# A change to a kernel

A Trainium2 kernel in Tile. Each change is traced through the code before it is run; then its result is given, and at the end why.

## The inputs

From the reference program:

~~~python
D_MODEL = 1024
BATCH = 1
SEQ = 128
DEPTH = 2
DEC_BATCH = 1
DEC_SEQ = 512
PAST_LEN = 128
GRID_W = 64
N_EVEN = (DEPTH + 1) // 2
N_ODD = DEPTH // 2
HEAD_DIM = 128
MIX_HALF = D_MODEL // 2
DN_HEADS = MIX_HALF // HEAD_DIM
DN_CHUNK = 64
SHORT_CONV = 3
HY_WIDTH = MIX_HALF
HY_ORDER = 2
HY_BANDS = 16
HY_EMB_DIM = 1 + 2 * HY_BANDS
HY_FFN = 64
HY_DECAY_PCT_SHORT = 0.3
HY_DECAY_PCT_LONG = 1.5
HY_TARGET = 1e-2
C_HEADS = MIX_HALF // HEAD_DIM
C_KV = C_HEADS // 2
D_HEADS = MIX_HALF // HEAD_DIM
D_KV = D_HEADS // 2
WINDOW = 128
Q_BLOCK = 128
ROPE_THETA = 10000.0
D_FF = 2816
FFN_CONV = 3
EPS = 1e-6
NEG_BIG = -1e30
EVEN_IN = 4 * DN_HEADS * HEAD_DIM + 4 * DN_HEADS + 3 * HY_WIDTH
ODD_IN = (C_HEADS + 2 * C_KV + D_HEADS + 2 * D_KV) * HEAD_DIM
F32 = jnp.float32
kernel_name = 'hybrid_diffusion_prefix_step'
~~~

The reference program's inputs, by name, type and shape:

~~~text
x_prompt: float32 [1, 128, 1024]
x_sample: float32 [1, 512, 1024]
state_dn: float32 [1, 1, 2, 4, 128, 128]
cache_k_c: float32 [1, 1, 128, 2, 128]
cache_v_c: float32 [1, 1, 128, 2, 128]
cache_k_d: float32 [1, 1, 128, 2, 128]
cache_v_d: float32 [1, 1, 128, 2, 128]
c: float32 [1, 1024]
c_ctx: float32 [1024]
final_norm: float32 [1024]
w_mod: float32 [2, 1024, 6144]
b_mod: float32 [2, 6144]
norm_mix: float32 [2, 1024]
norm_ffn: float32 [2, 1024]
w_out: float32 [2, 1024, 1024]
ffn_w_up: float32 [2, 1024, 5632]
ffn_conv_w: float32 [2, 3, 2816]
ffn_conv_b: float32 [2, 2816]
ffn_w_down: float32 [2, 2816, 1024]
ev_w_in: float32 [1, 1024, 3600]
dn_conv_w: float32 [1, 3, 1536]
dn_a_log: float32 [1, 2, 4]
dn_dt_bias: float32 [1, 2, 4]
dn_norm: float32 [1, 128]
hy_conv_w: float32 [1, 3, 1536]
hy_conv_b: float32 [1, 1536]
hy_w1: float32 [1, 33, 64]
hy_b1: float32 [1, 64]
hy_freq1: float32 [1, 64]
hy_w2: float32 [1, 64, 64]
hy_b2: float32 [1, 64]
hy_freq2: float32 [1, 64]
hy_w3: float32 [1, 64, 2048]
hy_bias: float32 [1, 2, 512]
od_w_in: float32 [1, 1024, 2048]
c_q_norm: float32 [1, 128]
c_k_norm: float32 [1, 128]
d_sink: float32 [1, 4]
~~~

## The kernel

This version passes the check below. Parts that the changes do not touch are left out, as marked.

~~~python
import math
from contextlib import ExitStack
import numpy as np
import concourse.bass as bass
import concourse.tile as tile
from concourse import mybir
from concourse._compat import with_exitstack
F32 = mybir.dt.float32
F32R = mybir.dt.float32r
BF16 = mybir.dt.bfloat16
AF = mybir.ActivationFunctionType
ALU = mybir.AluOpType
AX = mybir.AxisListType
PSUM = bass.MemoryType.PSUM
DRAM = bass.MemoryType.DRAM
P = 128
D = 1024
KD = 8
LS = 512
LP = 128
NT = 642
PO = 514
COFF = [0, 128, 256, 384, PO]
HALVES = ((0, 384), (384, 642))
CHALVES = ((0, 384, 0, 383), (382, 642, 383, 642))
PARTS = ((0, 512, 0), (PO, NT, 1))
HPARTS = (((0, 384, 0),), ((384, 512, 0), (PO, NT, 1)))
HCHUNKS = ((0, 1, 2), (3, 4))
BLK = [slice(128 * i, 128 * i + 128) for i in range(4)]
DFF = 2816
NF = 22
FGROUPS = ((0, 8), (8, 7), (15, 7))
EPS = 1e-6
SCALE = 128 ** -0.5
R2 = math.sqrt(0.5)
BIG = 1e30
PI_LO = 3.1415925
C1 = 6.28125
C2 = 2.0 * math.pi - C1
FW = 38.0
MAGIC = 12582912.0
RATE = 1.0
PCOL = {}
def _pcols():
    n = 0
    for name, w in (
        ("b_mod", 96), ("norm_mix", 16), ("norm_ffn", 16), ("final_norm", 8),
        ("ffn_conv_w", 2 * 3 * NF), ("ffn_conv_b", 2 * NF), ("dn_conv_w", 36),
        ("hy_conv_w", 36), ("hy_conv_b", 12), ("dn_norm", 1), ("c", 16),
        ("dn_a_log", 8), ("dn_dt_bias", 8), ("d_sink", 4),
        ("hy_b1", 1), ("hy_b2", 1), ("hy_freq1", 1), ("hy_freq2", 1),
    ):
        PCOL[name] = (n, n + w)
        n += w
    return n
NPAR = _pcols()
@with_exitstack
def hybrid_kernel(ctx: ExitStack, tc: tile.TileContext, A, O, debug=None):
    nc = tc.nc
    dbg = debug or {}
    perm = ctx.enter_context(tc.tile_pool(name="perm", bufs=1))
    slots = ctx.enter_context(tc.tile_pool(name="slots", bufs=20))
    wpool = ctx.enter_context(tc.tile_pool(name="wts", bufs=2))
# ... lines 64 to 66 left out
    def psum_phase(name, **bufs):
        banks.close()
        psum["pool"] = banks.enter_context(tc.tile_pool(name=name, bufs=1, space=PSUM))
        psum["bufs"] = bufs
    def bank(tag, s):
        return psum["pool"].tile([P, 512], F32, tag=tag, name=nm(s), bufs=psum["bufs"][tag])
    psum_phase("pp0", mm=3, s=1, d=3, w=1)
    tmp = ctx.enter_context(tc.tile_pool(name="tmp", bufs=2))
    dram = ctx.enter_context(tc.tile_pool(name="dram", bufs=1, space=DRAM))
    uid = [0]
    def nm(s):
        uid[0] += 1
        return f"{s}_{uid[0]}"
    def slot(s, shape=(P, 2, NT), dt=F32, pool=None):
        return (pool or slots).tile(list(shape), dt, tag="slot", name=nm(s))
    def mm_ps(s="mm"):
        return bank("mm", s)
    def s_ps(s="sp"):
        return bank("s", s)
    def d_ps(s):
        return bank("d", s)
    def w_ps(s):
        return bank("w", s)
    def h4(ap):
        return ap.rearrange("p (h d) -> p h d", h=4)
    def dump(name, ap):
        if name in dbg:
            nc.gpsimd.dma_start(dbg[name], ap)
    def run(gen):
        while True:
            try:
                next(gen)
            except StopIteration as e:
                return e.value
    pending = []
    def later(gen):
        if next(gen, gen) is not gen:
            pending.append(gen)
    def step():
        for g in list(pending):
            if next(g, g) is g:
                pending.remove(g)
    def merge(*parts):
        live = [[g, n, 0.0] for g, n in parts]
        while live:
            e = min(live, key=lambda e: e[2] / e[1])
            try:
                e[2] += next(e[0])
            except StopIteration:
                live.remove(e)
    def units(us):
        for u in us:
            yield from od_unit(u)
    def settle():
        while pending:
            step()
    ident = perm.tile([P, P], F32, tag="ident", name="ident")
    nc.sync.dma_start(ident, A["ident"])
    par = perm.tile([P, NPAR], F32, tag="par", name="par")
    nc.sync.dma_start(par, A["params"])
    def pc(name, i=0, n=1):
        a, b = PCOL[name]
        assert a + i + n <= b
        return par[:, a + i : a + i + n]
    identr = perm.tile([P, P], F32R, tag="identr", name="identr")
    nc.vector.tensor_copy(identr, ident)
    ones = perm.tile([P, 1], F32, tag="ones", name="ones")
    nc.vector.memset(ones, 1.0)
    mhalf = perm.tile([P, 1], F32, tag="mhalf", name="mhalf")
# ... lines 136 to 138 left out
    def rsqrt(out, in_, n):
        nc.gpsimd.tensor_tensor(out=out, in0=in_, in1=mhalf.broadcast_to([P, n]), op=ALU.pow)
    cs = perm.tile([P, KD, 32], F32, tag="cs", name="cs")
# ... lines 142 to 145 left out
    mod = perm.tile([P, 2, 48, 2], F32, tag="mod", name="mod")
    scl = perm.tile([P, 2, 2, KD, 2], F32, tag="scl", name="scl")
    def mod_chunk(layer, ch, bank_of):
        ps = bank_of("modps")
        for k in range(KD):
            raw = wpool.tile([P, 1024], F32, tag="wr", name=nm("wr"), bufs=3)
# ... lines 152 to 161 left out
    def mod_finish(layer, ch, ps):
        ev = wpool.tile([P, 256], F32, tag="mev", name=nm("mev"), bufs=1)
# ... lines 164 to 175 left out
    def mods(chunks, bank_of):
        for layer, ch in chunks:
            yield from mod_chunk(layer, ch, bank_of)
    def mod_scale(layer, w):
        ch = 1 + 3 * w
        gain = pc("norm_mix" if w == 0 else "norm_ffn", 8 * layer, 8)
        nc.vector.scalar_tensor_tensor(
            out=scl[:, layer, w], in0=mod[:, layer, 8 * ch : 8 * ch + 8, :], scalar=1.0,
            in1=gain[:, :, None].broadcast_to([P, KD, 2]), op0=ALU.add, op1=ALU.mult,
        )
    def mcol(layer, ch, d, m):
        return mod[:, layer, 8 * ch + d, m : m + 1]
    split = {"stack": ExitStack()}
    ctx.push(split["stack"])
    def split_phase(name, bufs):
        split["stack"].close()
        split["pool"] = split["stack"].enter_context(tc.tile_pool(name=name, bufs=bufs))
    def load_raw(ap, K, W=128):
        raw = wpool.tile([P, 1024], F32, tag="wr", name=nm("wr"), bufs=3)[:, : K * W]
        nc.sync.dma_start(raw, ap)
        return raw.rearrange("p (k c) -> p k c", k=K)
    def split_w(src, K):
        hi = split["pool"].tile([P, KD, 128], F32R, tag="wh", name=nm("wh"))
        lo = split["pool"].tile([P, KD, 128], F32R, tag="wl", name=nm("wl"))
        nc.scalar.copy(hi[:, :K], src)
        nc.vector.tensor_tensor(out=lo[:, :K], in0=src, in1=hi[:, :K].bitcast(F32), op=ALU.subtract)
        return hi, lo
    def mm3(ps, l, r, k, start, stop):
        nc.tensor.matmul(ps, l[0](k), r[0](k), start=start, stop=False)
        nc.tensor.matmul(ps, l[0](k), r[1](k), start=False, stop=False)
        nc.tensor.matmul(ps, l[1](k), r[0](k), start=False, stop=stop)
    class Act:
        def __init__(self, s, n=4, pool=None, lazy=False, gap=True):
            self.s, self.pool, self.gap = s, pool, gap
            self.hi, self.lo = {}, {}
            self.order = list(range(2 * n))
            if not lazy:
                for i in range(n):
                    self.pair(i)
        def pair(self, i):
            if i not in self.hi:
                self.hi[i] = slot(self.s + "h", dt=F32R, pool=self.pool)
                self.lo[i] = slot(self.s + "l", dt=F32R, pool=self.pool)
                for t in (self.hi[i], self.lo[i]) if self.gap else ():
                    nc.gpsimd.memset(t[:, :, 512:514].bitcast(F32), 0.0)
            return self.hi[i], self.lo[i]
        def h(self, k, a, b):
            return self.hi[k // 2][:, k % 2, a:b]
        def l(self, k, a, b):
            return self.lo[k // 2][:, k % 2, a:b]
        def r(self, a, b):
            return (lambda k: self.h(k, a, b)), (lambda k: self.l(k, a, b))
    def wl_of(w):
        return (lambda k: w[0][:, k, :]), (lambda k: w[1][:, k, :])
    def proj_parts(w, act, K, halves=HALVES):
        out = []
        for h_ in halves:
            out.append((yield from proj_half(w, act, K, h_)))
        return out
    def proj_half(w, act, K, half_):
        a, b = half_[:2]
        ps = mm_ps()
        for n, k in enumerate(act.order[:K]):
            mm3(ps[:, : b - a], wl_of(w), act.r(a, b), k, n == 0, n == K - 1)
            if n % 4 == 3:
                yield (b - a) * 0.005
        return ps
    def proj_T(*args):
        return run(proj_parts(*args))
    def new_acc():
        return tmp.tile([P, NT], F32, tag="acc", name=nm("acc"), bufs=1)
    def norm_stats(acc, rb, hf):
        cs = HCHUNKS[hf]
        n = len(cs)
        ps = s_ps("ss")
        for i, t in enumerate(cs):
            nc.tensor.matmul(ps[:, i : i + 1], acc[:, COFF[t] : COFF[t] + 128], ones, start=True, stop=True)
        v = tmp.tile([P, 3], F32, tag="nv", name=nm("nv"))[:, :n]
        nc.vector.tensor_scalar(out=v, in0=ps[:, :n], scalar1=1.0 / D, scalar2=EPS, op0=ALU.mult, op1=ALU.add)
        rs = tmp.tile([P, 3], F32, tag="nr", name=nm("nr"))[:, :n]
        rsqrt(rs, v, n)
        ps = s_ps("rb")
# ... lines 258 to 265 left out
    def norm_mod(x, rb, layer, w, act, hf, ds=range(KD)):
        c0, c1 = HALVES[hf]
        for d in ds:
            t = tmp.tile([P, NT], F32, tag="ft" if d % 2 else "fs", name=nm("nt"))
# ... lines 270 to 278 left out
    def sq_acc(acc, xt, first, c0=0, c1=NT):
        if first:
            nc.scalar.activation(acc[:, c0:c1], xt[:, c0:c1], AF.Square)
        else:
            q = tmp.tile([P, NT], F32, tag="fs", name=nm("sq"))
            nc.scalar.activation(q[:, c0:c1], xt[:, c0:c1], AF.Square)
            nc.vector.tensor_tensor(out=acc[:, c0:c1], in0=acc[:, c0:c1], in1=q[:, c0:c1], op=ALU.add)
    def residual(x, d, ps, layer, ch, hf):
        xt = x[d // 2][:, d % 2, :]
        c0 = HALVES[hf][0]
        for a, b, m in HPARTS[hf]:
            nc.vector.scalar_tensor_tensor(
                out=xt[:, a:b], in0=ps[:, a - c0 : b - c0], scalar=mcol(layer, ch, d, m), in1=xt[:, a:b],
                op0=ALU.mult, op1=ALU.add,
            )
    def load_x(s, src):
        x = [slot(s) for _ in range(4)]
        for i in range(4):
            nc.sync.dma_start(x[i], src[:, 2 * i : 2 * i + 2, :])
        return x
    def project_out(x, act, layer, ch, wsrc, K, then=None):
        acc = new_acc() if then else None
        rb = split["pool"].tile([P, NT], F32, tag="rb", name=nm("rb"), bufs=1) if then else None
        def out(d, w, hf):
            ps = run(proj_half(w, act, K, HALVES[hf]))
            residual(x, d, ps, layer, ch, hf)
            if then:
                sq_acc(acc, x[d // 2][:, d % 2, :], d == 0, *HALVES[hf])
# ... lines 307 to 322 left out
    def up_w(layer, f):
        return split_w(load_raw(A["w_up"][layer, f], KD), KD)
    def ffn(x, act, layer, then, pre, between=iter(())):
        gstack = ExitStack()
        gpool = gstack.enter_context(tc.tile_pool(name=f"g{layer}", bufs=8))
        for gi, (f0, n) in enumerate(FGROUPS):
            g = Act(f"g{layer}{gi}", 4, gpool, gap=False)
            for f in range(f0, f0 + n):
# ... lines 331 to 335 left out
                s = tmp.tile([P, NT], F32, tag="fs", name=nm("fs"))
# ... lines 337 to 350 left out
    def conv_T(ps, wname, w0, step, bias=None):
        t = tmp.tile([P, NT], F32, tag="ft", name=nm("cv"))
# ... lines 353 to 368 left out
    hspec = [[dram.tile([P, 12, 256], F32, tag=f"hs{o}{hf}", name=f"hs{o}{hf}") for hf in range(2)] for o in range(2)]
    GSPEC = (0, 3, 5, 7, 9)
    def sin_reduced(out, ps, fname, bname, n0, n):
        t = tmp.tile([P, NT], F32, tag="ft", name=nm("sa"))[:64, :n]
        k = tmp.tile([P, NT], F32, tag="fs", name=nm("sk"))[:64, :n]
        nc.vector.tensor_scalar(
            out=t, in0=ps, scalar1=pc(bname)[:64], scalar2=pc(fname)[:64], op0=ALU.add, op1=ALU.mult
        )
        nc.vector.tensor_scalar(out=k, in0=t, scalar1=1.0 / (2.0 * math.pi), scalar2=MAGIC, op0=ALU.mult, op1=ALU.add)
        nc.vector.tensor_scalar(out=k, in0=k, scalar1=-MAGIC, scalar2=None, op0=ALU.add)
        nc.vector.scalar_tensor_tensor(out=t, in0=k, scalar=-C1, in1=t, op0=ALU.mult, op1=ALU.add)
        nc.vector.scalar_tensor_tensor(out=t, in0=k, scalar=-C2, in1=t, op0=ALU.mult, op1=ALU.add)
        nc.vector.tensor_scalar(out=t, in0=t, scalar1=PI_LO, scalar2=-PI_LO, op0=ALU.min, op1=ALU.max)
        nc.scalar.activation(out[:, n0 : n0 + n], t, AF.Sin)
    def five(s):
        return slot(s, (P, 5, 256))
    def ten(s):
        a, b = five(s), five(s)
        return lambda i: a[:, i, :] if i < 5 else b[:, i - 5, :]
# ... lines 388 to 401 left out
    def load_dft(name, eng=nc.sync):
        t = [slot(name, (P, 10, P)), slot(name, (P, 8, P))]
        eng.dma_start(t[0], A[name][:, 0:10, :])
        eng.dma_start(t[1], A[name][:, 10:18, :])
        return lambda i, n=1: (t[0][:, i : i + n, :] if i < 10 else t[1][:, i - 10 : i - 10 + n, :]).rearrange("p n q -> p (n q)")
    dnc = dn_stack.enter_context(tc.tile_pool(name="dnc", bufs=2))
    filt_stack = dn_stack.enter_context(ExitStack())
    fp = filt_stack.enter_context(tc.tile_pool(name="filt", bufs=1))
    def filters():
        featsT = fp.tile([33, LS + LP], F32, tag="feats", name="featsT")
        nc.scalar.dma_start(featsT, A["featsT"])
        w1 = fp.tile([33, 64], F32, tag="w1", name="w1")
        nc.scalar.dma_start(w1, A["hy_w1"])
        w2 = fp.tile([64, 64], F32, tag="w2", name="w2")
        nc.scalar.dma_start(w2, A["hy_w2"])
        w3 = fp.tile([64, 2, 2, 512], F32, tag="w3", name="w3")
        nc.scalar.dma_start(w3, A["hy_w3"].rearrange("p (o r c) -> p o r c", o=2, r=2))
        hyb = fp.tile([1, 2, 512], F32, tag="hyb", name="hyb")
        nc.scalar.dma_start(hyb, A["hy_bias"])
        wsd = fp.tile([64, 2, 2, 512], F32, tag="wsd", name="wsd")
        nc.gpsimd.tensor_tensor(out=wsd[:, :, 0, :], in0=w3[:, :, 0, :], in1=w3[:, :, 1, :], op=ALU.add)
        nc.gpsimd.tensor_tensor(out=wsd[:, :, 1, :], in0=w3[:, :, 0, :], in1=w3[:, :, 1, :], op=ALU.subtract)
        z1 = fp.tile([64, LS + LP], F32, tag="z1", name="z1")
        z2 = fp.tile([64, LS + LP], F32, tag="z2", name="z2")
# ... lines 426 to 436 left out
        for hf in range(2):
            c0 = 256 * hf
            dec = fp.tile([P, 5, 256], F32, tag="dec", name=nm("dec"))
            nc.scalar.dma_start(dec, A["decay"][:, :, c0 : c0 + 256])
            for o in range(2):
# ... lines 442 to 467 left out
                for g in range(5):
                    st = fp.tile([P, 3, 256], F32, tag="hst", name=nm("hst"), bufs=2)
# ... lines 470 to 494 left out
    for n in range(2 * KD):
        next(first)
        if n % 2 == 0 and n < 8:
            x0.append(slot("x0"))
            nc.sync.dma_start(x0[-1], A["xT"][:, n : n + 2, :])
        if n >= 5 and n < 13:
            d = n - 5
            sq_acc(acc, x0[d // 2][:, d % 2, :], d == 0)
# ... lines 503 to 507 left out
    rb = fp.tile([P, NT], F32, tag="rb", name="rb0")
    h = Act("h0", gap=False)
    for hf in range(2):
        norm_stats(acc, rb, hf)
# ... lines 512 to 515 left out
    def unit_T(idx, j, conv=True):
        w = split_w(load_raw(A["w_in"][2 * idx + j], KD), KD)
        return (yield from proj_parts(w, h, KD, CHALVES if conv else HALVES))
    dn = {}
    def dnt(tag, dt=F32, bufs=2):
        return dn["pool"].tile([P, 512], dt, tag=tag, name=nm(tag), bufs=bufs)
    def dn1(tag, shape, dt=F32):
        return dnc.tile(list(shape), dt, tag=tag, name=tag, bufs=1)
# ... lines 524 to 529 left out
    nc.sync.dma_start(sel16, A["sel16"])
    def g40(s, dt=F32):
        return dn1(s, (P, 2, 5, 2, 2), dt)
    def chunk(j, r):
        return 4 if j == 4 else (j, 3 - j)[r]
    beta, gg, gct, glt = g40("beta"), g40("gg"), g40("gct"), g40("glt")
    nbeg, ekd, egl, eg, sp1, sp2 = g40("nbeg"), g40("ekd"), g40("egl"), g40("eg"), g40("sp1"), g40("sp2")
    gch, gcl = g40("gch", F32R), g40("gcl", F32R)
    ea = dn1("ea", (P, 2, 2, 2))
    ab = tmp.tile([P, NT], F32, tag="ft", name="ab")
    for a, b in HALVES:
        ps = s_ps("ab4")
        for r in range(2):
            for part in range(2):
                for j in range(4):
                    k = 4 * r + j
                    nc.tensor.matmul(
                        ps[32 * j : 32 * j + 32, : b - a], wab[:, k, :], (h.h, h.l)[part](k, a, b).bitcast(F32),
                        start=(r == 0 and part == 0), stop=(r == 1 and part == 1),
                    )
        nc.scalar.copy(ab[:, a:b], ps[:, : b - a])
    ps = s_ps("ab")
    for t, o in enumerate(COFF):
        nc.tensor.matmul(ps[:, 16 * t : 16 * t + 16], ab[:, o : o + 128], sel16, start=True, stop=True)
    hp2 = lambda ap: ap.rearrange("p (g h) -> p g h", g=2)
    for r in range(2):
        for j in range(5):
            o = 16 * chunk(j, r) + 4 * r
            nc.scalar.activation(beta[:, :, j, r, :], hp2(ps[:, o : o + 4]), AF.Exp, scale=-1.0)
            nc.vector.tensor_tensor(
                out=sp1[:, :, j, r, :], in0=hp2(ps[:, o + 8 : o + 12]), in1=hp2(pc("dn_dt_bias", 4 * r, 4)), op=ALU.add
            )
        nc.scalar.activation(ea[:, :, r, :], hp2(pc("dn_a_log", 4 * r, 4)), AF.Exp)
    nc.vector.tensor_scalar(out=beta, in0=beta, scalar1=1.0, scalar2=None, op0=ALU.add)
    nc.vector.reciprocal(beta, beta)
    nc.vector.scalar_tensor_tensor(out=sp2, in0=sp1, scalar=-1.0, in1=sp1, op0=ALU.mult, op1=ALU.min)
    nc.scalar.activation(sp2, sp2, AF.Exp)
    nc.scalar.activation(sp2, sp2, AF.Ln, bias=1.0)
    nc.vector.scalar_tensor_tensor(out=sp2, in0=sp1, scalar=0.0, in1=sp2, op0=ALU.max, op1=ALU.add)
    f4 = lambda ap: ap.rearrange("p r h -> p (r h)")
    for hp in range(2):
        nc.vector.scalar_tensor_tensor(
            out=gg[:, hp].rearrange("p j r h -> p j (r h)"), in0=sp2[:, hp].rearrange("p j r h -> p j (r h)"), scalar=-1.0,
            in1=f4(ea[:, hp])[:, None, :].broadcast_to([P, 5, 4]), op0=ALU.mult, op1=ALU.mult,
        )
    f40 = lambda t: t.rearrange("p g j r h -> p (g j r h)")
    ps = s_ps("gc")
    for r in range(2):
        nc.tensor.matmul(ps[:, 40 * r : 40 * r + 40], cmat[:, r, :], f40(gg), start=True, stop=True)
    nc.tensor.matmul(ps[:, 80:120], ones.broadcast_to([P, P]), f40(gg), start=True, stop=True)
    v40 = lambda ap: ap.rearrange("p (a r h) -> p a r h", r=2, h=2)
    for r in range(2):
# ... lines 582 to 590 left out
    def tr(srcs, bank=s_ps):
        ps = bank("tr")
        for i, src in enumerate(srcs):
            nc.tensor.transpose(ps[:, 128 * i : 128 * i + 128], src, ident)
        return ps[:, : 128 * len(srcs)]
    def bc(t, n):
        return t[:, :, None].broadcast_to([P, n, P])
    def blocks(ap):
        return ap.rearrange("p (n d) -> p n d", d=P)
    CPAIRS = ((0, 1), (2, 3), (4,))
    def tmp512(tag="fs"):
        return tmp.tile([P, NT], F32, tag=tag, name=nm(tag))[:, :512]
    def sumsq(dst, src, n):
        sq = tmp512()[:, : 128 * n]
        nc.scalar.activation(sq, src, AF.Square)
        nc.vector.tensor_reduce(out=dst, in_=blocks(sq), axis=AX.X, op=ALU.add)
    class Heads:
        pass
    def dn_keys(H, kT):
        H.khtok, H.khT = five("khtok"), five("khT")
        kh = lambda cp: H.khtok[:, cp[0] : cp[-1] + 1, :].rearrange("p c d -> p (c d)")
# ... lines 612 to 614 left out
        ss = dnc.tile([P, 10], F32, tag="ss", name=nm("ss"))
        rk = dnc.tile([P, 10], F32, tag="rk", name=nm("rk"))
# ... lines 617 to 622 left out
        for cp in CPAIRS:
            n0, n = 2 * cp[0], 2 * len(cp)
            nc.gpsimd.tensor_tensor(out=blocks(kh(cp)), in0=blocks(kh(cp)), in1=bc(rk[:, n0 : n0 + n], n), op=ALU.mult)
        yield
        yield
        for cp in CPAIRS:
            n = 2 * len(cp)
            ps = tr([kh(cp)[:, 128 * i : 128 * i + 128] for i in range(n)])
            nc.scalar.copy(H.khT[:, cp[0] : cp[-1] + 1, :].rearrange("p c d -> p (c d)"), ps)
    def dn_values(H, vT):
        H.vtok = five("vtok")
        for cp in CPAIRS:
            ps = tr([vT[:, i, COFF[c] : COFF[c] + 128] for c in cp for i in range(2)])
            nc.scalar.copy(H.vtok[:, cp[0] : cp[-1] + 1, :].rearrange("p c d -> p (c d)"), ps)
        yield
    def dn_queries(H, qT):
        H.qT = qT
        H.rq = dnc.tile([P, 10], F32, tag="rq", name=nm("rq"))
        qs = []
        for i in range(2):
            q = tmp.tile([P, NT], F32, tag="fs", name=nm("qs"))
            nc.scalar.activation(q, qT[:, i, :], AF.Square)
            qs.append(q)
        yield
        ps = s_ps("rq")
        for i, q in enumerate(qs):
            for c, o in enumerate(COFF):
                nc.tensor.matmul(ps[:, 2 * c + i : 2 * c + i + 1], q[:, o : o + 128], ones, start=True, stop=True)
        nc.vector.tensor_scalar(out=H.rq, in0=ps[:, :10], scalar1=EPS, scalar2=None, op0=ALU.add)
        rsqrt(H.rq, H.rq, 10)
        nc.vector.tensor_scalar(out=H.rq, in0=H.rq, scalar1=SCALE, scalar2=None, op0=ALU.mult)
        H.osum = five("osum")
        H.seen, H.intra, H.done = set(), {}, []
        H.S = dnc.tile([P, 512], F32, tag="S", name=nm("S"), bufs=3)
        for r in range(2):
            nc.scalar.dma_start(
                H.S[:, 256 * r : 256 * r + 256].rearrange("p (h e) -> p h e", h=2),
                A["state_dn"][r, 2 * H.hp : 2 * H.hp + 2].rearrange("h d e -> d h e"),
            )
    RH = [(r, i) for r in range(2) for i in range(2)]
    def half(ap, r):
        return ap[:, 256 * r : 256 * r + 256]
    def dn_intra(H, j):
        hp = H.hp
        at, a32 = dnt("at", bufs=4), dnt("a32")
        gv = lambda t: f4(t[:, hp, j])
        F = d_ps("F")
        for n, b in enumerate(BLK):
            for m, g in enumerate((gch, gcl)):
                nc.tensor.matmul(F[:, b], gv(g)[:, n : n + 1].broadcast_to([P, P]), identr, start=(m == 0), stop=(m == 1))
        nc.vector.tensor_tensor(out=blocks(at), in0=blocks(F), in1=bc(gv(gct), 4), op=ALU.subtract)
        yield
        for r, sgn in enumerate((1, -1)):
            nc.gpsimd.affine_select(
                out=blocks(half(a32, r)), in_=blocks(half(at, r)), compare_op=ALU.is_gt, fill=fill_pos, base=0,
                pattern=[[0, 2], [-sgn, P]], channel_multiplier=sgn,
            )
        for r, sgn in enumerate((1, -1)):
            nc.gpsimd.affine_select(
                out=blocks(half(at, r)), in_=blocks(half(at, r)), compare_op=ALU.is_ge, fill=fill_neg, base=0,
                pattern=[[0, 2], [sgn, P]], channel_multiplier=-sgn,
            )
        nc.scalar.activation(a32, a32, AF.Exp, scale=-1.0)
        nc.scalar.activation(at, at, AF.Exp)
        kh = [H.khT[:, chunk(j, r), 128 * i : 128 * i + 128] for r, i in RH]
        ps = d_ps("G")
        for b, k_ in zip(BLK, kh):
            nc.tensor.matmul(ps[:, b], k_, k_, start=True, stop=True)
        for n, b in enumerate(BLK):
            nc.vector.scalar_tensor_tensor(
                out=a32[:, b], in0=ps[:, b], scalar=gv(beta)[:, n : n + 1], in1=a32[:, b], op0=ALU.mult, op1=ALU.mult
            )
        yield
        def masked(eng, out, lv):
            v = lambda ap: ap.rearrange("p (r h d) -> p r h d", r=2, h=2)
            eng.tensor_tensor(
                out=v(out), in0=v(a32), in1=msk[:, lv, :, None, :].broadcast_to([P, 2, 2, P]), op=ALU.mult
            )
        X = dnt("dx", F32R, 6)
        q = dnt("dq", F32R)
        masked(nc.vector, q, 0)
        nc.vector.tensor_tensor(out=blocks(X), in0=blocks(q.bitcast(F32)), in1=ident[:, None, :].broadcast_to([P, 4, P]), op=ALU.add)
        ps = tr([X[:, b].bitcast(F32) for b in BLK], d_ps)
        Z = dnt("dz", F32R, 4)
        nc.scalar.copy(Z, ps)
        yield
        ps = d_ps("KQ")
        for (r, i), b, k_ in zip(RH, BLK, kh):
            o = COFF[chunk(j, r)]
            nc.tensor.matmul(ps[:, b], k_, H.qT[:, i, o : o + 128], start=True, stop=True)
        nc.vector.tensor_tensor(out=at, in0=ps, in1=at, op=ALU.mult)
        for lv in range(1, 7):
            am = dnt("am", F32R)
            masked(nc.gpsimd, am, lv)
            ps = d_ps("Q")
            for b in BLK:
                nc.tensor.matmul(ps[:, b], am[:, b], Z[:, b], start=True, stop=True)
            q = dnt("dq", F32R)
            nc.scalar.copy(q, ps)
            yield
            py, px = d_ps("Y"), d_ps("YT")
            for b in BLK:
                nc.tensor.matmul(py[:, b], X[:, b], q[:, b], start=True, stop=True)
            nc.tensor.matmul(px, identr, X, start=True, stop=False)
            for n, b in enumerate(BLK):
                nc.tensor.matmul(px[:, b], q[:, b], X[:, b], start=False, stop=(n == 3))
            Zn, Xn = dnt("dz", F32R, 4), dnt("dx", F32R, 6)
            nc.vector.tensor_tensor(out=Zn, in0=py, in1=Z.bitcast(F32), op=ALU.add)
            nc.scalar.copy(Xn, px)
            Z, X = Zn, Xn
            yield
        ps = d_ps("R")
        for b in BLK:
            nc.tensor.matmul(ps[:, b], a32[:, b], Z[:, b].bitcast(F32), start=True, stop=False)
            nc.tensor.matmul(ps[:, b], identr, Z[:, b], start=False, stop=True)
        q = dnt("dq", F32R)
        nc.vector.tensor_tensor(out=blocks(q), in0=ident[:, None, :].broadcast_to([P, 4, P]), in1=blocks(ps), op=ALU.subtract)
        yield
        ps = d_ps("ZR")
        for b in BLK:
            nc.tensor.matmul(ps[:, b], X[:, b], q[:, b], start=True, stop=True)
        zf = dnt("dx", bufs=6)
        nc.vector.tensor_tensor(out=zf, in0=ps, in1=Z.bitcast(F32), op=ALU.add)
        H.intra[j] = at, zf, kh
    def dn_chain(H, j):
        at, zf, kh = H.intra.pop(j)
        hp, S = H.hp, H.S
        gv = lambda t: f4(t[:, hp, j])
        t = dnt("dt", bufs=1)
        for r in range(2):
            nc.gpsimd.tensor_tensor(
                out=blocks(half(t, r)), in0=blocks(H.vtok[:, chunk(j, r), :]), in1=bc(beta[:, hp, j, r, :], 2), op=ALU.mult
            )
        if j != 3:
            kd = dnt("kd", bufs=1)
            for r in range(2):
                nc.gpsimd.tensor_tensor(
                    out=blocks(half(kd, r)), in0=blocks(H.khtok[:, chunk(j, r), :]), in1=bc(ekd[:, hp, j, r, :], 2), op=ALU.mult
                )
        if j < 4:
            ps = d_ps("kS")
            for b, k_ in zip(BLK, kh):
                nc.tensor.matmul(ps[:, b], k_, S[:, b], start=True, stop=True)
            for n, b in enumerate(BLK):
                nc.vector.scalar_tensor_tensor(
                    out=t[:, b], in0=ps[:, b], scalar=gv(nbeg)[:, n : n + 1], in1=t[:, b], op0=ALU.mult, op1=ALU.add
                )
            yield
        ps = d_ps("vn")
        for b in BLK:
            nc.tensor.matmul(ps[:, b], zf[:, b], t[:, b], start=True, stop=True)
        vn = dnt("vn", bufs=1)
        nc.scalar.copy(vn, ps)
        yield
        if j != 3:
            ps = d_ps("dS")
            for b in BLK:
                nc.tensor.matmul(ps[:, b], kd[:, b], vn[:, b], start=True, stop=True)
            sn = dnc.tile([P, 512], F32, tag="S", name=nm("S"), bufs=3)
            if j == 4:
                nc.scalar.copy(sn, ps)
                for r in range(2):
                    nc.scalar.dma_start(
                        O["state"][r, 2 * hp : 2 * hp + 2].rearrange("h d e -> d h e"), blocks(half(sn, r))
                    )
            else:
                for n, b in enumerate(BLK):
                    nc.vector.scalar_tensor_tensor(
                        out=sn[:, b], in0=S[:, b], scalar=gv(egl)[:, n : n + 1], in1=ps[:, b], op0=ALU.mult, op1=ALU.add
                    )
                H.S = sn
            yield
        if j == 4:
            ps = d_ps("o")
            for i in range(2):
                for r in range(2):
                    nc.tensor.matmul(ps[:, BLK[i]], at[:, BLK[2 * r + i]], vn[:, BLK[2 * r + i]], start=(r == 0), stop=(r == 1))
            nc.scalar.copy(H.osum[:, 4, :], ps[:, :256])
            yield
            return
        ps = d_ps("qS")
        for n, (r, i) in enumerate(RH):
            c = chunk(j, r)
            nc.tensor.matmul(ps[:, BLK[n]], H.qT[:, i, COFF[c] : COFF[c] + 128], S[:, BLK[n]], start=True, stop=True)
        for n, (r, i) in enumerate(RH):
            o_ = H.osum[:, chunk(j, r), 128 * i : 128 * i + 128]
            g_ = gv(eg)[:, n : n + 1]
            if chunk(j, r) in H.seen:
                nc.vector.scalar_tensor_tensor(out=o_, in0=ps[:, BLK[n]], scalar=g_, in1=o_, op0=ALU.mult, op1=ALU.add)
            else:
                nc.scalar.activation(o_, ps[:, BLK[n]], AF.Copy, scale=g_)
        yield
        ps = d_ps("o")
        for b in BLK:
            nc.tensor.matmul(ps[:, b], at[:, b], vn[:, b], start=True, stop=True)
        for r in range(2):
            c = chunk(j, r)
            H.seen.add(c)
            nc.vector.tensor_tensor(out=H.osum[:, c, :], in0=half(ps, r), in1=H.osum[:, c, :], op=ALU.add)
        yield
    def lockstep(gens):
        gens = list(gens)
        while gens:
            for g in list(gens):
                try:
                    next(g)
                except StopIteration:
                    gens.remove(g)
                yield
    def chains(pair):
        for H, j in pair:
            yield from dn_chain(H, j)
            H.done.append(j)
            yield from outputs(H)
    def outputs(H):
        while H.done and H.hp in zTs:
            cs = COMPLETES.get(H.done.pop(0))
            if cs:
                yield from dn_out(H, zTs[H.hp], *mix.pair(H.hp), cs)
    def dn_gate(hp):
        zT = slot("zT")
        for j in range(2):
            ps = yield from unit_T(12 + hp, j, conv=False)
            for (a, b), p_ in zip(HALVES, ps):
                nc.scalar.activation(zT[:, j, a:b], p_[:, : b - a], AF.Silu)
            nc.vector.tensor_scalar(out=zT[:, j, :], in0=zT[:, j, :], scalar1=pc("dn_norm"), scalar2=None, op0=ALU.mult)
        return zT
    def dn_out(H, zT, hi, lo, cs):
# ... lines 851 to 855 left out
        ss = dnc.tile([P, 4], F32, tag="os", name=nm("os"))[:, :n]
# ... lines 857 to 862 left out
        rk = dnc.tile([P, 4], F32, tag="ok", name=nm("ok"))[:, :n]
# ... lines 864 to 871 left out
        ps = tr([og[:, 256 * ci + 128 * i : 256 * ci + 128 * i + 128] for i in range(2) for ci in range(len(cs))])
# ... lines 873 to 880 left out
    COMPLETES = {4: range(4, 5), 2: range(1, 3), 3: range(0, 4, 3)}
    hy_tok = [dram.tile([P, 2, 5, 256], F32, tag=f"ht{hf}", name=f"ht{hf}") for hf in range(2)]
    hy_x2 = [dram.tile([P, 2, NT], F32, tag=f"hx{hf}", name=f"hx{hf}") for hf in range(2)]
    def hyena_in(hf, kind):
        f0 = {0: 8, 1: 0, 2: 4}[kind] + 2 * hf
        def finish(j, ps):
# ... lines 887 to 892 left out
            st = tmp.tile([P, NT], F32, tag="fs", name=nm("ht"))
# ... lines 894 to 902 left out
        def TT(eng, o_, a, b, op):
            eng.tensor_tensor(out=o_, in0=a, in1=b, op=op)
        def STT(o_, a, s_, b):
            nc.vector.scalar_tensor_tensor(out=o_, in0=a, scalar=s_, in1=b, op0=ALU.mult, op1=ALU.add)
# ... lines 907 to 927 left out
    def hyena_load(hf):
        hs.zh = five("zh")
        nc.sync.dma_start(hs.zh, hy_tok[hf][:, 0])
        if hf == 0:
            hs.dfw, hs.dinv, hs.out = load_dft("dft_f"), load_dft("dft_i"), {}
    def hyena_order(hf, o):
# ... lines 934 to 939 left out
        for g in range(5):
            n = 3 if g in (0, 4) else 2
            H = slot("H", (P, 3, 256))
# ... lines 943 to 988 left out
        ps = mm_ps("ivp")
# ... lines 990 to 1014 left out
    def hyena_out(hf, hi, lo):
        x2 = hs.out[hf]
        for a, b, _ in PARTS:
            hh = hi[:, :, a:b]
            nc.scalar.copy(hh, x2[:, :, a:b])
            nc.vector.tensor_tensor(out=lo[:, :, a:b], in0=x2[:, :, a:b], in1=hh.bitcast(F32), op=ALU.subtract)
    def heads_in(hp):
        H = Heads()
        H.hp, H.ready = hp, 0
        heads[hp] = H
        def finish(T, ps, w, j, fn):
            t = conv_T(ps, "dn_conv_w", w, 12)
            nc.scalar.activation(T[:, j, :], t, AF.Silu)
            if j == 1:
                yield
                yield
                yield from fn(H, T)
                H.ready += 1
        for n, (w0, fn) in enumerate(((4, dn_keys), (8, dn_values), (0, dn_queries))):
            T = slot("T")
            for j in range(2):
                later(finish(T, (yield from unit_T(3 * hp + n, j)), w0 + 2 * hp + j, j, fn))
    heads, zTs = {}, {}
    mix = Act("mix", lazy=True)
    mix.order = [4, 5, 6, 7, 0, 1, 2, 3]
    def fills():
        yield from heads_in(1)
        for hf in range(2):
            for kind in range(3):
                yield from hyena_in(hf, kind)
        for hp in range(2):
            zTs[hp] = yield from dn_gate(hp)
        ready[0] = True
        for hf in range(2):
            hyena_load(hf)
            for o in range(2):
                for _ in hyena_order(hf, o):
                    yield 1.8
            hyena_out(hf, *mix.pair(2 + hf))
            yield from outputs(heads[0])
    fill_mods = mods([(0, ch) for ch in range(2, 6)], w_ps)
    ready = [False]
    def with_mods(gen):
        for c in gen:
            yield c
            step()
            if ready[0]:
                yield next(fill_mods, 0.0)
    fill = with_mods(fills())
    credit = [0.0]
    def pull():
        credit[0] += RATE
        while credit[0] > 0.0:
            credit[0] -= next(fill, 100.0)
    merge((with_mods(heads_in(0)), 38.4 * 1.2), (filt, FW))
    while heads[0].ready < 3:
        step()
    filt_stack.close()
    dn["pool"] = dn_stack.enter_context(tc.tile_pool(name="dn", bufs=2))
    prev = []
    for pair in (((0, 0), (0, 1)), ((0, 2), (0, 3)), ((0, 4), (1, 4)), ((1, 0), (1, 1)), ((1, 2), (1, 3))):
        while any(hp not in heads or heads[hp].ready < 3 for hp, _ in pair):
            pull()
        for _ in lockstep([dn_intra(heads[hp], j) for hp, j in pair] + [chains(prev)]):
            pull()
        prev = [(heads[hp], j) for hp, j in pair]
    for _ in chains(prev):
        pull()
    for _ in fill:
        pass
    settle()
    for hp in range(2):
        run(outputs(heads[hp]))
    for _ in fill_mods:
        step()
# ... lines 1090 to 1095 left out
    def wout(layer):
        return lambda d: A["w_out"][layer, d]
    def into(x, layer, w, act):
        def take(hf, rb):
            norm_mod(x, rb, layer, w, act, hf)
            if hf == 0:
                pre.extend((up_w(layer, 0), up_w(layer, NF)))
        pre = []
        return take, pre
    h = Act("h1", gap=False)
    take, pre = into(x, 0, 1, h)
    project_out(x, mix, 0, 2, wout(0), KD, take)
    between = mods(((1, 0), (1, 1)), w_ps)
    h2 = Act("h2", gap=False, lazy=True)
    od_w = {}
    def od_weights(u, j):
        raw = load_raw(A["od_w_in"][u][:, 1024 * j : 1024 * j + 1024], 4, 256)
        hi, lo = (
            split["pool"].tile([P, 1024], F32R, tag=t_, name=nm("o" + t_)).rearrange("p (k c) -> p k c", k=4) for t_ in ("wh", "wl")
        )
        nc.scalar.copy(hi, raw)
        nc.vector.tensor_tensor(out=lo, in0=raw, in1=hi.bitcast(F32), op=ALU.subtract)
        od_w.setdefault(u, []).append((hi, lo))
    xs = dram.tile([P, KD, NT], F32, tag="xs", name="xs")
# ... lines 1120 to 1137 left out
    vpool = odv.enter_context(tc.tile_pool(name="odv", bufs=1))
    qTs, kTs = [[None, None], [None, None]], [None, None]
    vs = vpool.tile([P, 5, 512], F32, tag="vs", name="vs")
    ck = vpool.tile([P, 4, 128], F32, tag="ck", name="ck")
    nc.scalar.dma_start(ck, A["cache_kT"])
    cv = vpool.tile([P, 4, 128], F32, tag="cv", name="cv")
# ... lines 1144 to 1147 left out
    od = od_stack.enter_context(tc.tile_pool(name="od", bufs=2))
    rope = od.tile([P, 2, 4, 128], F32, tag="rope", name="rope", bufs=1)
    nc.scalar.dma_start(rope, A["rope"])
    gains = od.tile([P, 2, 128], F32, tag="gains", name="gains", bufs=1)
# ... lines 1152 to 1176 left out
    def od_post(ps, u, t):
# ... lines 1178 to 1184 left out
        y = od.tile([P, 256], F32, tag="oy", name=nm("oy"), bufs=3)
        nc.scalar.copy(y, ps)
        if mixer == 0:
            sq = od.tile([P, 256], F32, tag="osq", name=nm("osq"))
            nc.scalar.activation(sq, y, AF.Square)
            ss = od.tile([P, 2], F32, tag="oss", name=nm("oss"))
            nc.vector.tensor_reduce(out=ss, in_=two(sq), axis=AX.X, op=ALU.add)
            nc.vector.tensor_scalar(out=ss, in0=ss, scalar1=1.0 / 128, scalar2=EPS, op0=ALU.mult, op1=ALU.add)
            rs = od.tile([P, 2], F32, tag="ors", name=nm("ors"))
# ... lines 1194 to 1200 left out
        if t < 4:
            t2 = od.tile([P, 256], F32, tag="ot2", name=nm("ot2"))
# ... lines 1203 to 1221 left out
    def a_ps(s):
        return bank("a", s)
    att = {}
    def small(s_, n):
        return att["pool"].tile([P, n], F32, tag=s_, name=nm(s_), bufs=2)
    def pt_tile():
        return att["pool"].tile([P, 512], F32, tag="pt", name=nm("pt"), bufs=att["pt"])
    def p_tile():
        return att["pool"].tile([P, 512], F32, tag="pl", name=nm("pl"), bufs=att["pl"])
    def out_T(ps, n, f, a, b):
        hi, lo = mix.pair(f // 2)
        hh = hi[:, f % 2 : f % 2 + n, a:b]
        src = ps.rearrange("p (n t) -> p n t", n=n)
        nc.scalar.copy(hh, src)
        nc.vector.tensor_tensor(out=lo[:, f % 2 : f % 2 + n, a:b], in0=src, in1=hh.bitcast(F32), op=ALU.subtract)
    sink = pc("d_sink", 0, 4)
    def neg_max(mx, nmx, sk):
        if sk is None:
            nc.vector.tensor_scalar(out=nmx, in0=mx, scalar1=-SCALE, scalar2=None, op0=ALU.mult)
        else:
            nc.vector.scalar_tensor_tensor(out=nmx, in0=mx, scalar=SCALE, in1=sk, op0=ALU.mult, op1=ALU.max)
            nc.vector.tensor_scalar(out=nmx, in0=nmx, scalar1=-1.0, scalar2=None, op0=ALU.mult)
    def inverse(sm, nmx, n, sk):
        if sk is not None:
            se = small("se", 4)[:, :n]
            nc.vector.tensor_tensor(out=se, in0=nmx, in1=sk, op=ALU.add)
            nc.scalar.activation(se, se, AF.Exp)
            nc.vector.tensor_tensor(out=sm, in0=sm, in1=se, op=ALU.add)
        nc.vector.reciprocal(sm, sm)
    def q_of(mixer, i, a, b):
        return qTs[mixer][i // 2][:, i % 2, a:b]
    def k_of(mixer, i, a, b):
        return kTs[mixer][:, i // 2, a:b]
    def prompt_att(mixer):
        ps = a_ps("sp")
# ... lines 1257 to 1271 left out
        ps = tr([pl[:, b] for b in BLK], a_ps)
# ... lines 1273 to 1275 left out
        ps = a_ps("op")
# ... lines 1277 to 1401 left out
    def together(gens):
        gens = list(gens)
        while gens:
            for g in list(gens):
                c = next(g, None)
                if c is None:
                    gens.remove(g)
                else:
                    yield c
    run(units(range(4)))
    settle()
    with ExitStack() as es:
        att.update(pool=es.enter_context(tc.tile_pool(name="att0", bufs=2)), pl=5, pt=2)
# ... lines 1415 to 1418 left out
    with ExitStack() as es:
        att.update(pool=es.enter_context(tc.tile_pool(name="att1", bufs=2)), pl=9, pt=4)
        identb = att["pool"].tile([P, P], BF16, tag="identb", name="identb", bufs=1)
        nc.vector.tensor_copy(identb, ident)
        band = att["pool"].tile([P, 2, P], BF16, tag="band", name="band", bufs=1)
# ... lines 1424 to 1429 left out
        def rest():
            for c in mods([(1, ch) for ch in range(2, 6)], w_ps):
                yield c
                step()
# ... lines 1434 to 1443 left out
    def final(hf, rb):
        c0, c1 = HALVES[hf]
        for i, y in enumerate(ys):
            for j in range(2):
                nc.vector.scalar_tensor_tensor(
                    out=y[:, j, c0:c1], in0=x[i][:, j, c0:c1], scalar=pc("final_norm", 2 * i + j), in1=rb[:, c0:c1],
                    op0=ALU.mult, op1=ALU.mult,
                )
            nc.sync.dma_start(O["yT"][:, 2 * i : 2 * i + 2, c0:c1], y[:, :, c0:c1])
    ffn(x, h, 1, final, pre)
def _constants():
# ... lines 1455 to 1457 left out
    c["sel16"] = np.tile(np.eye(32, 16, dtype=f32), (4, 1))
# ... lines 1459 to 1465 left out
        same = (i[:, None] // (2 * w)) == (i[None, :] // (2 * w))
# ... lines 1467 to 1482 left out
    N, M = 1024, 256
    p = np.arange(P, dtype=np.float64)
    q = np.arange(P)
    F = np.zeros((18, P, P))
    I = np.zeros((18, P, P))
# ... lines 1488 to 1499 left out
    I[0], I[1], I[2], I[3] = ci * lo, ci * ~lo, si * lo, si * ~lo
# ... lines 1501 to 1509 left out
    I[16] = np.where(q == 0, 1.0, 2.0)[:, None] / M * np.cos(ang).T
    I[17] = -2.0 / M * np.sin(ang).T
    I[17][0] = (-1.0) ** p / M
# ... lines 1513 to 1523 left out
def _units(w, c=128):
    k, n = w.shape[0] // P, w.shape[1] // c
    return np.ascontiguousarray(w.reshape(k, P, n, c).transpose(2, 1, 0, 3)).reshape(n, P, k * c)
# ... lines 1527 to 1534 left out
    def put(name, v):
        lo, hi = PCOL[name]
        assert v.shape[-1] == hi - lo
        par[: v.shape[0], lo:hi] = v
# ... lines 1539 to 1574 left out
OUTS = {"yT": (P, KD, NT), "state": (2, 4, P, P), "new_k": (2, P, 256), "new_v": (2, P, 256)}
def arrays_of(inputs):
    i = {k: np.asarray(v) for k, v in inputs.items()}
    return {k: np.ascontiguousarray(v) for k, v in (_layout(i) | _constants()).items()}
def results_of(r):
    y = r["yT"]
    ys = y[:, :, :512].transpose(2, 1, 0).reshape(1, LS, D)
    yp = y[:, :, PO:].transpose(2, 1, 0).reshape(1, LP, D)
    kv = lambda t: t.reshape(1, 1, LP, 2, P)
    return (
        np.ascontiguousarray(yp), np.ascontiguousarray(ys), r["state"].reshape(1, 1, 2, 4, P, P),
        kv(r["new_k"][0]), kv(r["new_v"][0]), kv(r["new_k"][1]), kv(r["new_v"][1]),
    )
def build(arrays, debug=None):
    import concourse.bacc as bacc
    nc = bacc.Bacc("TRN2", target_bir_lowering=False, num_devices=1)
    A = {
        k: nc.dram_tensor(f"in_{k}", v.shape, mybir.dt.from_np(v.dtype), kind="ExternalInput").ap()
        for k, v in arrays.items()
    }
    O = {k: nc.dram_tensor(f"out_{k}", s, F32, kind="ExternalOutput").ap() for k, s in OUTS.items()}
    dbg = {k: nc.dram_tensor(f"dbg_{k}", s, F32, kind="ExternalOutput").ap() for k, s in (debug or {}).items()}
    with tile.TileContext(nc) as tc:
        hybrid_kernel(tc, A, O, dbg)
    return nc
def kernel(**inputs):
    from concourse.bass_utils import run_bass_kernel_spmd
    arrays = arrays_of(inputs)
    nc = build(arrays)
    r = run_bass_kernel_spmd(nc, [{f"in_{k}": v for k, v in arrays.items()}], core_ids=[0])
    return results_of({k: r.results[0][f"out_{k}"] for k in OUTS})
~~~

## The check

Each version is built for the chip and then run in the instruction-level simulator with its race detector on. The run must end, and the outputs must be finite and agree with the reference within bounds. A version can fail by a data race, a semaphore race, a deadlock, NaN or inf, wrong values, a read of memory that it has not written, or a refusal by the build. The simulator fills memory that was never written with NaN and refuses most reads of bytes that still belong to an earlier tile. Tile gives a tile its slot at its first write; tiles of one tag take their slots in the order in which the code first writes them, while other ready work may be reordered; a deadlock over slots is found when the kernel is built.

## Change 1, to the kernel above

~~~diff
--- before.py
+++ after.py
@@ -533,7 +533,10 @@
     def chunk(j, r):
         return 4 if j == 4 else (j, 3 - j)[r]
     beta, gg, gct, glt = g40("beta"), g40("gg"), g40("gct"), g40("glt")
-    nbeg, ekd, egl, eg, sp1, sp2 = g40("nbeg"), g40("ekd"), g40("egl"), g40("eg"), g40("sp1"), g40("sp2")
+    nbeg, ekd, egl, eg = g40("nbeg"), g40("ekd"), g40("egl"), g40("eg")
+    sp1, sp2 = (
+        tmp.tile([P, NT], F32, tag=t_, name="sp" + t_)[:, :40].rearrange("p (g j r h) -> p g j r h", g=2, j=5, r=2) for t_ in ("ft", "fs")
+    )
     gch, gcl = g40("gch", F32R), g40("gcl", F32R)
     ea = dn1("ea", (P, 2, 2, 2))
     ab = tmp.tile([P, NT], F32, tag="ft", name="ab")
@@ -662,9 +665,10 @@
     RH = [(r, i) for r in range(2) for i in range(2)]
     def half(ap, r):
         return ap[:, 256 * r : 256 * r + 256]
-    def dn_intra(H, j):
+    def dn_intra(H, j, share):
         hp = H.hp
-        at, a32 = dnt("at", bufs=4), dnt("a32")
+        at, a32 = dnt("at", bufs=5), dnt("a32")
+        pos = [share["of"].index((hp, chunk(j, r))) for r in range(2)]
         gv = lambda t: f4(t[:, hp, j])
         F = d_ps("F")
         for n, b in enumerate(BLK):
@@ -685,12 +689,16 @@
         nc.scalar.activation(a32, a32, AF.Exp, scale=-1.0)
         nc.scalar.activation(at, at, AF.Exp)
         kh = [H.khT[:, chunk(j, r), 128 * i : 128 * i + 128] for r, i in RH]
-        ps = d_ps("G")
-        for b, k_ in zip(BLK, kh):
-            nc.tensor.matmul(ps[:, b], k_, k_, start=True, stop=True)
+        every = [(heads[p_], c, i) for p_, c in share["of"] for i in range(2)]
+        if "G" not in share:
+            ps = share["G"] = d_ps("G")
+            for b, (H_, c, i) in zip(BLK, every):
+                k_ = H_.khT[:, c, 128 * i : 128 * i + 128]
+                nc.tensor.matmul(ps[:, b], k_, k_, start=True, stop=True)
+        ps = share["G"]
         for n, b in enumerate(BLK):
             nc.vector.scalar_tensor_tensor(
-                out=a32[:, b], in0=ps[:, b], scalar=gv(beta)[:, n : n + 1], in1=a32[:, b], op0=ALU.mult, op1=ALU.mult
+                out=a32[:, b], in0=ps[:, BLK[2 * pos[n // 2] + n % 2]], scalar=gv(beta)[:, n : n + 1], in1=a32[:, b], op0=ALU.mult, op1=ALU.mult
             )
         yield
         def masked(eng, out, lv):
@@ -706,11 +714,17 @@
         Z = dnt("dz", F32R, 4)
         nc.scalar.copy(Z, ps)
         yield
-        ps = d_ps("KQ")
-        for (r, i), b, k_ in zip(RH, BLK, kh):
-            o = COFF[chunk(j, r)]
-            nc.tensor.matmul(ps[:, b], k_, H.qT[:, i, o : o + 128], start=True, stop=True)
-        nc.vector.tensor_tensor(out=at, in0=ps, in1=at, op=ALU.mult)
+        if "KQ" not in share:
+            ps = share["KQ"] = d_ps("KQ")
+            for b, (H_, c, i) in zip(BLK, every):
+                k_ = H_.khT[:, c, 128 * i : 128 * i + 128]
+                nc.tensor.matmul(ps[:, b], k_, H_.qT[:, i, COFF[c] : COFF[c] + 128], start=True, stop=True)
+        ps = share["KQ"]
+        if pos == [0, 1]:
+            nc.vector.tensor_tensor(out=at, in0=ps, in1=at, op=ALU.mult)
+        else:
+            for r in range(2):
+                nc.vector.tensor_tensor(out=half(at, r), in0=half(ps, pos[r]), in1=half(at, r), op=ALU.mult)
         for lv in range(1, 7):
             am = dnt("am", F32R)
             masked(nc.gpsimd, am, lv)
@@ -723,20 +737,20 @@
             py, px = d_ps("Y"), d_ps("YT")
             for b in BLK:
                 nc.tensor.matmul(py[:, b], X[:, b], q[:, b], start=True, stop=True)
-            nc.tensor.matmul(px, identr, X, start=True, stop=False)
-            for n, b in enumerate(BLK):
-                nc.tensor.matmul(px[:, b], q[:, b], X[:, b], start=False, stop=(n == 3))
+            for b in BLK:
+                nc.tensor.matmul(px[:, b], q[:, b], X[:, b], start=True, stop=True)
             Zn, Xn = dnt("dz", F32R, 4), dnt("dx", F32R, 6)
             nc.vector.tensor_tensor(out=Zn, in0=py, in1=Z.bitcast(F32), op=ALU.add)
-            nc.scalar.copy(Xn, px)
+            nc.vector.tensor_tensor(out=Xn, in0=px, in1=X.bitcast(F32), op=ALU.add)
             Z, X = Zn, Xn
             yield
         ps = d_ps("R")
         for b in BLK:
-            nc.tensor.matmul(ps[:, b], a32[:, b], Z[:, b].bitcast(F32), start=True, stop=False)
-            nc.tensor.matmul(ps[:, b], identr, Z[:, b], start=False, stop=True)
+            nc.tensor.matmul(ps[:, b], a32[:, b], Z[:, b].bitcast(F32), start=True, stop=True)
+        iz = dnt("am")
+        nc.gpsimd.tensor_tensor(out=blocks(iz), in0=ident[:, None, :].broadcast_to([P, 4, P]), in1=blocks(Z.bitcast(F32)), op=ALU.subtract)
         q = dnt("dq", F32R)
-        nc.vector.tensor_tensor(out=blocks(q), in0=ident[:, None, :].broadcast_to([P, 4, P]), in1=blocks(ps), op=ALU.subtract)
+        nc.vector.tensor_tensor(out=q, in0=iz, in1=ps, op=ALU.subtract)
         yield
         ps = d_ps("ZR")
         for b in BLK:
@@ -748,13 +762,14 @@
         at, zf, kh = H.intra.pop(j)
         hp, S = H.hp, H.S
         gv = lambda t: f4(t[:, hp, j])
-        t = dnt("dt", bufs=1)
+        own = hp == 1 and j == 4
+        t = dnt("dz", bufs=4) if own else dnt("dt", bufs=1)
         for r in range(2):
             nc.gpsimd.tensor_tensor(
                 out=blocks(half(t, r)), in0=blocks(H.vtok[:, chunk(j, r), :]), in1=bc(beta[:, hp, j, r, :], 2), op=ALU.mult
             )
         if j != 3:
-            kd = dnt("kd", bufs=1)
+            kd = dnt("dz", bufs=4) if own else dnt("kd", bufs=1)
             for r in range(2):
                 nc.gpsimd.tensor_tensor(
                     out=blocks(half(kd, r)), in0=blocks(H.khtok[:, chunk(j, r), :]), in1=bc(ekd[:, hp, j, r, :], 2), op=ALU.mult
@@ -771,7 +786,7 @@
         ps = d_ps("vn")
         for b in BLK:
             nc.tensor.matmul(ps[:, b], zf[:, b], t[:, b], start=True, stop=True)
-        vn = dnt("vn", bufs=1)
+        vn = dnt("dz", bufs=4) if own else dnt("vn", bufs=1)
         nc.scalar.copy(vn, ps)
         yield
         if j != 3:
@@ -1071,14 +1086,19 @@
         step()
     filt_stack.close()
     dn["pool"] = dn_stack.enter_context(tc.tile_pool(name="dn", bufs=2))
-    prev = []
-    for pair in (((0, 0), (0, 1)), ((0, 2), (0, 3)), ((0, 4), (1, 4)), ((1, 0), (1, 1)), ((1, 2), (1, 3))):
+    rounds = (
+        (((0, 0), (0, 3)), ()), (((0, 1), (0, 2)), (0,)), (((1, 0), (1, 3)), (1, 2, 3)),
+        (((1, 1), (1, 2)), (0,)), (((0, 4), (1, 4)), (1, 2, 3)),
+    )
+    for n, (pair, steps) in enumerate(rounds):
         while any(hp not in heads or heads[hp].ready < 3 for hp, _ in pair):
             pull()
-        for _ in lockstep([dn_intra(heads[hp], j) for hp, j in pair] + [chains(prev)]):
+        of = list(dict.fromkeys((hp, chunk(j, r)) for hp, j in pair for r in range(2)))
+        share = {"of": of}
+        behind = chains([(heads[0 if n < 3 else 1], j) for j in steps])
+        for _ in lockstep([dn_intra(heads[hp], j, share) for hp, j in pair] + [behind]):
             pull()
-        prev = [(heads[hp], j) for hp, j in pair]
-    for _ in chains(prev):
+    for _ in lockstep([chains([(heads[hp], 4)]) for hp in range(2)]):
         pull()
     for _ in fill:
         pass
~~~

### Trace

1. Hunks in order.
- a. `sp1`, `sp2` move from `dnc` to `tmp` tags "ft", "fs" (bufs 2), 40 columns.
- b. `dn_intra` takes `share`; "at" goes from 4 to 5 slots; new `pos`.
- c. The "G" bank (tag d, 3 banks) is made once per round and read by both intras across a yield.
- d. "KQ" likewise.
- e. `px`: identity matmul removed, four start/stop matmuls, `Xn` by a VectorE add.
- f. "R": identity matmul removed; new `iz` on tag "am" by GpSimd.
- g. `t`, `kd`, `vn` of chain (1,4) come from tag "dz" (4 slots).
- h. New rounds; the last two chains run in lockstep.

2. Hunk a: can "ft" hold both tiles? `sp1` is allocated, then `ab`, both "ft": two slots. `ab` is written first (`nc.scalar.copy(ab[:, a:b], ...)`), then `sp1`. The r and j loops write all 40 elements of `sp1` before `in0=sp1`. `sp2` is written whole by its first operation. `gg` is the last reader of `sp2`, and no printed line between takes "ft" or "fs". Both tiles are dead well before `heads_in`.

3. `of` and `pos` by hand. `chunk(j,r)` is 4 for j=4, else `(j, 3 - j)[r]`.
- Round 0: chunks 0,3,3,0 give `of=[(0,0),(0,3)]`; `pos` is [0,1] for j=0 and [1,0] for j=3.
- Round 1: `of=[(0,1),(0,2)]`; [0,1] and [1,0].
- Round 4: `of=[(0,4),(1,4)]`; [0,0] and [1,1].

`every` has 4 entries, block `2*idx+i`. `RH[n]` is `(n//2, n%2)`, so `BLK[2*pos[n//2]+n%2]` is chunk(j,r), head i. For (1,4), n=2 reads block 2, `heads[1].khT[:,4,0:128]`, as the old code did. `half(ps,pos[r])` covers blocks 2·pos and 2·pos+1 against `at` blocks (r,0),(r,1). The indices agree. Only VectorE reads these banks.

4. Does a shared bank outlast its slot? `lockstep` yields after each `next`, so the order is A, pull, B, pull, chain, pull. "G" is written in A's second segment and last read in B's second; "KQ" is written in A's fourth, followed by A's "Q", and B reads it before its own "Q". At most KQ and one Q are live, 2 of 3. The printed fills use `mm`, `s` and `w` banks; `hyena_order` and `dn_out` are partly left out. Even one more d tile in that gap would fit.

5. Hunks e and f, values and flags. Old `Xn = X + qᵀX`; new is `px + X`, the same. Old `q = I − (a32ᵀZ + Z)`; new is `(I − Z) − a32ᵀZ`. Each block is a single start/stop matmul. The Trainium skill, PSUM — Partial Sum Buffer, states that a first matmul clears bits and leaves data, that VectorE may take one tensor input from PSUM, and that GpSimd has no PSUM access. `Xn` and `q` each have one PSUM input; `iz` reads `ident` and `Z`, both SBUF. The VectorE write to an F32R tile has the form of the `Zn` line beside it. `iz` on "am" (2 slots, F32, same size) is written and read in one segment, after level 6's `am` was consumed by "Q". The engines and operands are legal.

6. Chain order. Head 0: chain 0 in round 1 (intra 0 from round 0), chains 1,2,3 in round 2 (intras from rounds 1,1,0). Head 1: chain 0 in round 3, chains 1,2,3 in round 4. Every `H.intra.pop(j)` finds its entry, `S` advances 0→3, and j=4 never reads `S`. `H.seen` after j=0 is {0,3}, after j=1 {0,1,2,3}; `COMPLETES` fires at 2, 3, 4 as before.

7. "at", 5 slots; `at(h,j)` is freed by its chain's last "o" matmul.
- Rounds 0, 1: (0,0),(0,3),(0,1),(0,2): 4.
- Round 2 start: (0,0) is free; 3 live plus (1,0),(1,3) make 5.
- Round 3 start: chains 1–3 were all issued in round 2; 2+2=4.
- Round 4 start: (1,3),(1,1),(1,2) plus (0,4),(1,4) make 5.

The peak equals `bufs=5` exactly, which is enough.

8. "dx", 6 slots, holds X and `zf`. At `Xn` for A the live X tiles are X_A, X_B, Xn_A: 3. At `zf` for A: X_A, X_B, zf_A. Held `zf` at the start of rounds 0–4: 0, 2, 3, 2, 3. Round 1: `zf(0,0)` dies in the chain's second segment, giving at most 5. Round 2: `zf(0,3),(0,1),(0,2)` plus 3 is 6, and falls as each chain passes "vn". Round 4 repeats this. Does a seventh arise? B's `Xn` comes after the add that last reads X_A, so the count stays at 3. Six fits six.

9. "dz", 4 slots. In a round: Z_A, Z_B, Zn: 3. In the final lockstep both Z tiles are dead after `zf`'s add. Chain (1,4) takes `t`, `kd`, `vn`: 3, while chain (0,4) uses "dt", "kd", "vn". Had both used the single "kd": kd(1,4) would wait on "dS" of (0,4); `own` removes that. Bank order: vn0, vn1, dS0, dS1, o0, o1, each evacuated in its segment.

10. "S", 3 slots, shared by both heads. Writes in program order: S0₀, S1₀ (by `dn_queries` during the pulls), sn(0,0), sn(0,1), sn(0,2). S1₀ is held until chain (1,0). At `sn` in chain (0,1): S1₀, `S`, `sn` make 3; the prior S was last read by "qS" of the previous chain. In round 3: S(0,2) was last read by chain (0,3), so 2. In the final step S(1,2) is dead and two `sn` are live. The tag never needs a fourth.

11. "slots", 20 slots. Head 0's `khtok`, `khT`, `vtok`, `qT`, `osum` now live to the final step, formerly to about round 3. With head 1 that is 10 tiles, alongside `zT` ×2 (one tile per head), `mix` pairs (up to 8), `h`, `x0` and the hyena tiles. A deadlock needs a write of a new "slot" tile, issued before chains (·,4), with all 20 held by tiles whose last reader comes later. The hyena allocations (`hyena_order`, `ten`) and the last readers of `x0` are left out, so the peak cannot be formed. From printed lines: `h` (8) is last read by `dn_gate`, before `hyena_load`; `mix.pair(0)`, `pair(1)` arise on the first `dn_out`, in rounds 2 and 4. Head 0's five tiles and `zT` now overlap more of the hyena phase. Nothing printed shows the count passing 20.

12. Space. "at" grows by 512×4 = 2048 bytes per partition; `sp1`, `sp2` give back 160 bytes of data each. The total cannot be formed from the printed lines.

13. Weighing. No fault is certain. Values, flags, operands and the tags at, dx, dz, S and d all close by count. Two possible faults remain on unprinted lines: a slot deadlock on "slots" from head 0's longer life, then lack of SBUF for the fifth "at". The riskiest new access is B's read of `share["KQ"]` across a yield, closed by `ps = share["KQ"]` being read before B's `d_ps("Q")`, with 2 of 3 banks live. The forecast is that the version passes.

Verdict before the run: it passes the check (chance of passing: 70 in 100).

### Result

The version passed the check.

## Why change 1 passed

A near version deadlocked:

~~~text
DeadlockException: Deadlock detected!
Tile wr_1305_6506 (needed by I-6507, InstDMACopy from kernel.py::195) is waiting for a slot of tag 'wr' of pool 'wts' (bufs=3); all of that tag's slots are held by wr_1286_6315, wr_1291_6376, wr_1298_6441.
Tile vn_1224_6085 (needed by I-6086, InstTensorCopy from kernel.py::789) is waiting for a slot of tag 'vn' of pool 'dn' (bufs=1); all of that tag's slots are held by vn_1218_6060.
If the tiles on a line above must be live at the same time, raise bufs= for their tag or give some of them another tag.
  line 1622, in kernel: nc = build(arrays)
  line 1616, in build: with tile.TileContext(nc) as tc:
~~~

From that version to this one:

~~~diff
--- before.py
+++ after.py
@@ -763,5 +763,6 @@
         hp, S = H.hp, H.S
         gv = lambda t: f4(t[:, hp, j])
-        t = dnt("dt", bufs=1)
+        own = hp == 1 and j == 4
+        t = dnt("dz", bufs=4) if own else dnt("dt", bufs=1)
         for r in range(2):
             nc.gpsimd.tensor_tensor(
@@ -769,5 +770,5 @@
             )
         if j != 3:
-            kd = dnt("kd", bufs=1)
+            kd = dnt("dz", bufs=4) if own else dnt("kd", bufs=1)
             for r in range(2):
                 nc.gpsimd.tensor_tensor(
@@ -786,5 +787,5 @@
         for b in BLK:
             nc.tensor.matmul(ps[:, b], zf[:, b], t[:, b], start=True, stop=True)
-        vn = dnt("vn", bufs=1)
+        vn = dnt("dz", bufs=4) if own else dnt("vn", bufs=1)
         nc.scalar.copy(vn, ps)
         yield
~~~

The easiest place to break was the last `lockstep`, which interleaves chains (0,4) and (1,4). The rule comes from the check's description and the code: tiles of one tag are first written in code order, and a slot frees after its tile's last access, for `vn` a read.

On tag "d" the order is "vn", "vn", "dS", "dS", "o", "o", head 0 first in each pair. With one "vn" slot, `nc.scalar.copy(vn, ps)` of head 1 waits for head 0's "o" matmuls, the last readers of head 0's `vn`. That "o" bank comes after head 1's "dS" bank, whose matmuls read head 1's `vn`. The cycle is closed.

The message shows it: I-6086 needs `vn_1224_6085` while `vn_1218_6060` holds the only slot. These are the two j=4 tiles: the lines that differ change only chain (1,4), whose `vn` is the last one written and directly follows that of chain (0,4). The `wr` wait is likely a consequence. The build gave no program.

`vn = dnt("dz", bufs=4) if own else dnt("vn", bufs=1)` breaks the cycle. Both `Z` tiles are dead after the `zf` adds, so `t`, `kd` and `vn` take 3 of 4 slots. In the original kernel and in the rounds, `chains` runs one chain after another, so one slot suffices. A shared "kd" alone likely only delays head 1 (not run).

On a chip. No chip run of this version is shown, and a pass in the simulator leaves that open.

The trace in hindsight. The forecast was right. Step 9 decided it by counting 3 of 4 "dz" slots. It credited `own` with removing the "kd" wait, which is real but is not the cycle; the message names "vn". Step 13 therefore ranked `share["KQ"]` above the true risk.

Step 8 is false in "plus 3 is 6": `zf(0,1)` dies in the chain's second segment, before any `X` is written, so the peak is 5.

Step 10's place for S1₀ and step 11's rounds for `mix.pair` guessed the pull timing. Step 11 is also false for two of head 0's five tiles: chain (0,4) reads neither `khT` nor `qT`, so in the printed lines both are last read by the "KQ" matmuls of round 4, not in the final step. Steps 4, 11 and 12 rested on left-out lines. The pass settles both open doubts for this build: "slots" does not deadlock, and the fifth "at" fits.

To carry over. When two generators that ran one after another are put in lockstep, check each single-slot tag they share. If the second tile feeds a write that another tag's order places before the first tile's last reader, the build deadlocks.
